# A change to a kernel

A Trainium2 kernel in raw Bass. Each change is traced through the code before it is run; then its result is given, and at the end why.

## The inputs

From the reference program:

~~~python
D_MODEL = 1024
BATCH = 1
SEQ = 1024
DEPTH = 2
DEC_BATCH = 8
DEC_SEQ = 1
PAST_LEN = 8192
PAGE_SIZE = 128
D_LRU = D_MODEL // 2
LRU_HEADS = 8
LRU_HD = D_LRU // LRU_HEADS
LRU_C = 8.0
CONV_W = 4
RET_HEADS = 4
RET_DK = D_MODEL // 16
RET_DV = 2 * RET_DK
D_RET = RET_HEADS * RET_DV
ROPE_BASE = 10000.0
SSD_HD = 64
D_SSD = D_MODEL // 2
SSD_HEADS = D_SSD // SSD_HD
SSD_GROUPS = 2
SSD_DSTATE = 128
SSD_CONV_DIM = D_SSD + 2 * SSD_GROUPS * SSD_DSTATE
D_MIX = D_LRU + D_RET + D_SSD
IN_SIZES = (D_LRU, D_LRU, RET_HEADS * RET_DK, RET_HEADS * RET_DK, D_RET, D_RET, D_SSD, SSD_CONV_DIM, SSD_HEADS)
D_IN = 2 * D_LRU + 2 * RET_HEADS * RET_DK + 2 * D_RET + D_SSD + SSD_CONV_DIM + SSD_HEADS
CHUNK = 128
D_FF = 128 * ((8 * D_MODEL // 3 + 127) // 128)
FFN_CONV_W = 3
EPS = 1e-6
kernel_name = 'hybrid_lru_retention_ssd_convffn_step'
~~~

The reference program's inputs, by name, type and shape:

~~~text
x_prompt: float32 [1, 1024, 1024]
x_sample: float32 [8, 1, 1024]
state_lru_conv: float32 [2, 8, 3, 512]
state_lru_h: float32 [2, 8, 512]
state_ret: float32 [2, 8, 4, 64, 128]
state_ssd_conv: float32 [2, 8, 3, 1024]
state_ssd: float32 [2, 8, 8, 64, 128]
state_ffn_conv: float32 [2, 8, 2, 2816]
norm_mix_g: float32 [2, 1024]
w_in: float32 [2, 1024, 4104]
lru_conv_w: float32 [2, 4, 512]
lru_conv_b: float32 [2, 512]
lru_wr: float32 [2, 8, 64, 64]
lru_br: float32 [2, 512]
lru_wi: float32 [2, 8, 64, 64]
lru_bi: float32 [2, 512]
lru_lambda: float32 [2, 512]
ret_norm_g: float32 [2, 4, 128]
ssd_conv_w: float32 [2, 4, 1024]
ssd_conv_b: float32 [2, 1024]
ssd_dt_bias: float32 [2, 8]
ssd_a_log: float32 [2, 8]
ssd_d: float32 [2, 8]
ssd_norm_g: float32 [2, 512]
w_out: float32 [2, 1536, 1024]
norm_ffn_g: float32 [2, 1024]
ffn_w_up: float32 [2, 1024, 5632]
ffn_conv_w: float32 [2, 3, 2816]
ffn_conv_b: float32 [2, 2816]
ffn_w_down: float32 [2, 2816, 1024]
norm_final_g: float32 [1024]
~~~

## The kernel

This version passes the check below. Parts that the changes do not touch are left out, as marked.

~~~python
from contextlib import ExitStack
import numpy as np
import concourse.bass as bass
from concourse import mybir
ALU = mybir.AluOpType
ACT = mybir.ActivationFunctionType
F32 = mybir.dt.float32
F32R = mybir.dt.float32r
AX_X = mybir.AxisListType.X
P = 128
D_MODEL, SEQ, DEPTH, DEC = 1024, 1024, 2, 8
PAST_LEN = 8192
# ... lines 13 to 41 left out
_consts = [("causal", 128), ("decay", 512), ("qdec", 256),
           ("kdec", 4), ("cdec", 2), ("gamma", 2)]
# ... lines 44 to 95 left out
        at, upto, done = {}, 0.0, 0.0
# ... lines 97 to 129 left out
        self.nc, self.ctx, self.before = nc, ctx, before
        self.sems, self.count, self.at, self.delta = {}, {}, {}, {}
# ... lines 132 to 136 left out
    def on(self, kind, key=None, n=1):
        self.count[kind] = self.count.get(kind, 0) + n
        self.at[kind, key] = (self.count[kind], [x for x, _ in self.loops])
        return self.sem(kind), n
    def loop(self, name, turns, var):
        return _Loop(self, name, turns, var)
    def value(self, kind, key, last=False):
# ... lines 144 to 154 left out
    def after(self, kind, key=None):
        return self.sem(kind), self.value(kind, key)
class Line:
    def __init__(self, sg, kind):
        self.sg, self.kind, self.n = sg, kind, 0
    def step(self):
        self.n += 1
        return self.sg.on(self.kind, self.n)
    def last(self):
        return self.sg.after(self.kind, self.n)
def pick(tile, base, blk, stride, off, n=1):
    if isinstance(blk, int):
        at = base + blk * stride + off
# ... lines 168 to 185 left out
def build(nc, io, ctx, before):
    sg = Signals(nc, ctx, before)
# ... lines 188 to 201 left out
    ident = sb("ident", [P, P])[:]
# ... lines 203 to 209 left out
    with ExitStack() as mixer:
        def mx(name, shape, dt=F32):
            return mixer.enter_context(nc.sbuf_tensor("sb_" + name, shape, dt))
        pt = mx("pt", [P, 6, T])
        h_hi = mx("h_hi", [P, KD, T], F32R)
        ch = mx("ch", [P, 3584])
        ev = mx("ev", [P, 2, T])
        skip2 = mx("skip2", [P, 256])
        cbm = mx("cbm", [P, 128])
        mx("gap", [P, 160])
        h_lo = mx("h_lo", [P, KD, T], F32R)
        tok = mx("tok", [P, 5, 72])
        tk = mx("tk", [P, 3, 64])
        con = mx("con", [P, NCON])
        xt2 = mx("xt2", [P, 2, T])
    p_hi = sb("p_hi", [P, 7, 4, H], F32R)
    p_lo = sb("p_lo", [P, 7, 4, H], F32R)
    fpt = sb("fpt", [P, 2, T])
    rawx = sb("rawx", [P, 1024])
    wsum = sb("wsum", [P, 512])
    tab = sb("tab", [P, T])
    ps = ctx.enter_context(nc.psum_tensor("ps", [P, 8, 512], F32))
    ab = ps[:, 4:6, :]
    abf = ab.rearrange("p a n -> p (a n)")
    def C(name, i=0, n=1):
        return con[:, CON[name] + i:CON[name] + i + n]
    def A(name, i=0, n=1):
        return par[:, COL[name] + i:COL[name] + i + n]
    T0, T1 = ch[:, 0:T], ch[:, T:2 * T]
    gate_w = ch[:, 2 * T:2 * T + 256].rearrange("p (a n) -> p a n", a=2)
    def W(c):
        return ch[:, 512 * (c % 3):512 * (c % 3) + 512]
    def xdt(c):
        return ch[:, 1536 + 640 * (c % 2):1536 + 640 * (c % 2) + 256]
    def xwl(c):
        return ch[:, 1792 + 640 * (c % 2):1792 + 640 * (c % 2) + 256]
    def btok(c):
        return ch[:, 2048 + 640 * (c % 2):2048 + 640 * (c % 2) + 128]
    St, junk = ch[:, 3072:3328], ch[:, 3328:3584]
    def skip(c):
        return ch[:, 2816:3072] if c % 2 == 0 else skip2[:]
    def kd(c):
        return ch[:, 896 * (c % 2):896 * (c % 2) + 128]
    def sT(c):
        return ch[:, 896 * (c % 2) + 128:896 * (c % 2) + 384]
# ... lines 255 to 262 stand in the diff
        return ap.rearrange("p (g n) -> p g n", g=NG)
    def cols(c):
        return slice(c * CHUNK, (c + 1) * CHUNK)
    def gc(g):
        return slice(g * TG, (g + 1) * TG)
    d = slice(SEQ, T)
    M0 = 2
    LAST_IN = RING["in", INS[-1], NG - 1]
    def xt(u):
        return pt[:, 2:4, :] if u in (2, 4) else xt2[:]
    def values_ready(u):
        r = RING["in", TILE0[UNITS[u]] + 3, NG - 1]
        return sg.after(f"p_free{r % NB}", r)
    def Y(u):
        if u == 4:
            return h_hi[:, KD - 2:KD, :], h_lo[:, KD - 2:KD, :]
        return y_hi[:], y_lo[:]
    DT = [(0, 384), (384, 384), (768, T - 768)]
    dtT = ch[:, 3072:3456]
    n0, n1 = slice(0, H), slice(H, T)
    ta, tb = tab[:, n0], tab[:, n1]
    def g2(ap):
        return ap.rearrange("p (g n) -> p g n", g=2)
    def pair_bank(b):
        return ps[:, b:b + 2, 0:HG]
    def plain_bank(n):
        return ps[:, 4:7, :] if n % 2 == 0 else ps[:, 0:3, :]
    def down_bank(n):
        return ps[:, 3:6, :] if n % 2 == 0 else ps[:, 0:3, :]
    def w_place(t, e):
        r = e % 3
        return t[:, r // 2, 512 * (r % 2):512 * (r % 2) + 512]
    def f_place(f):
        return rawx[:] if f % 3 == 2 else w_raw[:, f % 3, :]
    def f_slot(b, i):
        return i if b is None else 4 + i
    def f_loaded(layer, b, i):
        f = f_slot(b, i)
        sem, n = sg.sem(f"f_raw{f % 3}"), 16 * (f // 3 + 1)
        if b is None:
            return sem, layer * (16 * RAWS) + n
# ... lines 304 to 309 left out
        per, first, step = STEPS[kind]
# ... lines 311 to 331 left out
        at = (I1 if k < 4 else I2) * 4 * H + (k % 4) * H
# ... lines 333 to 336 left out
        step = 4 * H - TG
# ... lines 338 to 346 left out
    def parts(m):
        return [slice(0, 512), slice(512, T)] if m in (0, KD - 1) else [slice(0, T)]
# ... lines 349 to 353 left out
    def _(sp):
        def step():
            sp.sem_inc(sg.sem("sync_steps"), 1)
# ... lines 357 to 362 left out
        sp.dma_start(ident, io["con"][:, 0:P]).then_inc(*sg.on("ident_loaded", None, 16))
# ... lines 364 to 367 left out
        with sp.Fori(0, DEPTH) as layer, sg.loop("layer", DEPTH, layer):
# ... lines 369 to 449 left out
            def segments(u, c):
                if c >= 3:
                    sp.wait_ge(*sg.after("b_done", (u, c - 3)))
# ... lines 453 to 457 left out
                sp.dma_start(W(c), src.unsqueeze(0).to_broadcast([P, 512])).then_inc(*sg.on(f"seg_loaded{c % 3}", (u, c), 16))
# ... lines 459 to 469 left out
            def store_prompt_state(u):
                sp.wait_ge(*sg.after("bwork", (u, NCH - 1)))
                step()
                if u < 4:
                    sp.dma_start(io["o_ssd_p"][layer, u - 2], St).then_inc(*sg.on("small_stored", (u, 0), 16))
                else:
                    sp.dma_start(io["o_ret_p"][layer, u - 4], St[:, 0:128]).then_inc(*sg.on("small_stored", (u, 0), 16))
            def store_sample_states(u):
                sp.wait_ge(*sg.after("dec_state_done", u))
                step()
                if u < 4:
                    new = ch[:, 0:2048].rearrange("p (a n) -> p a n", a=2)
# ... lines 482 to 632 left out
    def _(pool):
        pool.wait_ge(*sg.after("ones_ready"))
        pool.nop().then_inc(sg.sem("w_split_done"), FREE)
        def hi_of(o, a, cols):
            nc.gpsimd.tensor_tensor(o, a, ones[:, 0:1].to_broadcast([P, cols]), ALU.mult).then_inc(sg.sem("w_hi_done"), 1)
# ... lines 638 to 640 left out
        with pool.Fori(0, DEPTH) as layer, sg.loop("layer", DEPTH, layer):
# ... lines 642 to 693 left out
            def split_half(q, h, n):
                s = slice(512 * h, 512 * h + 512)
# ... lines 696 to 708 left out
    def _(pe):
        mm = nc.tensor.matmul
# ... lines 711 to 716 left out
        def three(o, wh, wl, ah, al, first, last):
            mm(o, wh, ah, start=first, stop=False)
            mm(o, wh, al, start=False, stop=False)
            return mm(o, wl, ah, start=False, stop=last)
# ... lines 721 to 730 left out
        def in_piece(p):
# ... lines 732 to 737 left out
            for k in range(KD):
                c = slice(k * P, (k + 1) * P)
# ... lines 740 to 744 left out
        def out_piece(p):
# ... lines 746 to 754 left out
            for k in range(2):
                c = slice((mo % 4 * 2 + k) * P, (mo % 4 * 2 + k + 1) * P)
# ... lines 757 to 761 left out
        def first_out_pieces(u, pieces):
# ... lines 763 to 767 left out
            for k in range(2):
# ... lines 769 to 771 left out
                for o, (_, _, mo, g) in zip(banks, pieces):
                    c = slice((mo % 4 * 2 + k) * P, (mo % 4 * 2 + k + 1) * P)
                    mm(o, w_hi[:, q, c], yh[:, k, gc(g)], start=k == 0, stop=False)
                    mm(o, w_lo[:, q, c], yh[:, k, gc(g)], start=False, stop=False)
                    weights_done()
                pe.wait_ge(*(sg.after("y_split", u) if k else sg.after("y_split", (u, "half"))))
                for o, p in zip(banks, pieces):
                    c = slice((p[2] % 4 * 2 + k) * P, (p[2] % 4 * 2 + k + 1) * P)
                    ins = mm(o, w_hi[:, q, c], yl[:, k, gc(p[3])], start=False, stop=k == 1)
                    if k == 1:
                        ins.then_inc(*sg.on("p_ready", RING[p]))
        def fin_piece(p):
# ... lines 784 to 789 left out
            for k in range(4):
                yh, yl = Y(4 + k // 2)
                c = slice((mo % 2 * 4 + k) * P, (mo % 2 * 4 + k + 1) * P)
# ... lines 793 to 800 left out
                    in_piece(p)
                elif p[0] == "fin":
                    fin_piece(p)
                else:
                    out_piece(p)
        def token_sums(key, freed=None):
            for c in range(NCH + 1):
                s = slice(c * CHUNK, min((c + 1) * CHUNK, T))
                ins = mm(ps[0:s.stop - s.start, 7, c:c + 1], rstd[:, s], ones[:, 0:1], start=True, stop=True)
                if c == 0 and freed:
                    ins.then_inc(sg.sem(freed), 1)
            ins.then_inc(*sg.on("tok_sum", key))
        def spread_rstd(key):
            pe.wait_ge(*sg.after("tok_rstd", key))
            for c in range(NCH + 1):
                n = min(CHUNK, T - c * CHUNK)
                o = ps[:, 4, 400:408] if c == NCH else ps[:, (7, 3)[c // 4], (c % 4) * CHUNK:(c % 4) * CHUNK + n]
                ins = nc.tensor.transpose(o, rt[0:n, c:c + 1].to_broadcast([n, P]), ident[0:n, 0:n])
            ins.then_inc(*sg.on("tok_spread", key))
        def a_ssd(u, c):
            s, a = cols(c), 4 + c % 2
            if c == 0:
                pe.wait_ge(*sg.after("silu", (u, 3)))
                pe.wait_ge(*sg.after("y_split", u - 1))
            for n, t in enumerate((pt[:, 0, s], xt(u)[:, 0, s], xt(u)[:, 1, s])):
                nc.tensor.transpose(ps[:, a, 128 * n:128 * n + 128], t, ident)
            mm(ps[:, a, 384:512], pt[:, 0, s], pt[:, 1, s], start=True, stop=True).then_inc(*sg.on("a_done", (u, c)))
            weights_done()
        def b_ssd(u, c):
            s = cols(c)
            pe.wait_ge(*sg.after("awork", (u, c)))
            if c == 0:
                pe.wait_ge(*sg.after("gate_act", u))
            else:
                pe.wait_ge(*sg.after("bwork", (u, c - 1)))
            for h in range(4):
                mm(ps[:, 6, 64 * h:64 * h + 64], W(c)[:, 128 * h:128 * h + 128], xdt(c)[:, 64 * h:64 * h + 64],
                   start=True, stop=True)
            mm(ps[:, 6, 256:512], pt[:, 1, s], St, start=True, stop=True)
            for j in range(2):
                nc.tensor.transpose(ps[:, 7, 256 + 128 * j:384 + 128 * j], pt[:, Z0[u] + j, s], ident)
# ... lines 842 to 863 stand in the diff
            pe.wait_ge(*sg.after("vg_ready", (u, c)))
            if c > 0:
                pe.wait_ge(*sg.after("bwork", (u, c - 1)))
                pe.wait_ge(*sg.after("sq_done", (u, c - 1)))
# ... lines 868 to 875 stand in the diff
                for h in range(4):
                    v = tok[0:8, w, 56 + 4 * u + h:57 + 4 * u + h].to_broadcast([8, 64])
                    c0, r0 = 256 + 16 * w + 8 * (h // 2), 64 * (h % 2)
                    ins = mm(ab[r0:r0 + 64, 0, c0:c0 + 8], v, ident[0:8, 0:8], start=True, stop=True)
            ins.then_inc(*sg.on("dec_pe", (u, 0)))
            weights_done()
            run(PLAN[u]["d0"])
            pe.wait_ge(*sg.after("dec_exp", u))
            for k in range(2):
                pe.wait_ge(*sg.after("dec_ready", (u, k)))
                for b in range(DEC):
                    ins = nc.tensor.transpose(abf[:, b * 128:(b + 1) * 128],
                                              pt[:, k, SEQ + b:SEQ + b + 1].to_broadcast([P, P]), ident)
                ins.then_inc(*sg.on("dec_pe", (u, 1 + k)))
                run(PLAN[u][f"d{1 + k}"])
        def decode_r(u):
            run(PLAN[u]["d0"])
            pe.wait_ge(*sg.after("bwork", (u, NCH - 1)))
            pe.wait_ge(*sg.after("v_wide", u))
            for b in range(DEC):
                n = slice(b * 128, (b + 1) * 128)
                ins = nc.tensor.transpose(abf[:, n], raw[:, 1, n], ident)
                weights_done()
            ins.then_inc(*sg.on("dec_pe", (u, 1)))
            run(PLAN[u]["d1"])
            pe.wait_ge(*sg.after("dec_state_done", u))
            for b in range(DEC):
                ins = mm(ab[:, 0, 2 * b:2 * b + 2], raw[:, 0, b * 128:(b + 1) * 128], qs[:, b, :], start=True, stop=True)
            ins.then_inc(*sg.on("dec_pe", (u, 2)))
            run(PLAN[u]["d2"])
        def tail(u):
            pe.wait_ge(*sg.after("ys_ready", u))
            if u >= 4:
                pe.wait_ge(*sg.after("sq_done", (u, NCH - 1)))
            turned = [xt(u)[:, 0, d], xt(u)[:, 1, d]]
            if u >= 4:
                turned += [pt[:, Z0[u], d], pt[:, Z0[u] + 1, d]]
            for n, t in enumerate(turned):
                ins = nc.tensor.transpose(ps[0:8, 6, 128 * n:128 * n + 128], t, ident)
            ins.then_inc(*sg.on("ys_turned", u))
            run(PLAN[u]["t"])
# ... lines 917 to 919 left out
            for j in range(2):
                ins = mm(o[:, 8 * j:8 * j + 8], s_y[:, 128 * j:128 * j + 128], ident[0:8, 0:8], start=True, stop=True)
            ins.then_inc(*sg.on("p_ready", r))
            for j in range(2):
                pe.wait_ge(*sg.after("scaled", (u, j)))
                for c in range(NCH):
                    a = 4 + 2 * j + c // 4
                    ins = nc.tensor.transpose(ps[:, a, 128 * (c % 4):128 * (c % 4) + 128], xt(u)[:, j, cols(c)], ident)
                ins.then_inc(*sg.on("turned", (u, j)))
            weights_done()
        def gates(u, n):
# ... lines 931 to 941 left out
            for q in range(2):
                h = slice(64 * q, 64 * q + 64)
                ins = mm(ps[:, b0 + q, 0:TG], gate_w[h, j, :], pt[h, XC[u] + j, gc(g)], start=True, stop=True)
# ... lines 945 to 947 left out
        for _ in range(20):
            mm(ps[:, 3, 0:128], ones[:], ones[:], start=True, stop=True)
        with pe.Fori(0, DEPTH) as layer, sg.loop("layer", DEPTH, layer):
            def tile_k(bank0, q, k, last):
                w = slice(k * P, (k + 1) * P)
# ... lines 953 to 978 left out
            for k in range(KD):
                for g, (c0, n) in enumerate(DT):
                    ins = mm(ps[32 * g:32 * g + 8, 3, 0:n], A("wdt", 8 * k, 8), x[:, k, c0:c0 + n],
# ... lines 982 to 990 left out
            for c in range(NCH + 1):
                g, n = c // 3, min(CHUNK, T - c * CHUNK)
                q = slice(32 * g, 32 * g + 8)
                o = ps[0:n, 4 + g, 8 * (c % 3):8 * (c % 3) + 8]
                ins = mm(o, dtT[q, c % 3 * CHUNK:c % 3 * CHUNK + n], ident[q, 32 * g:32 * g + 8], start=True, stop=True)
# ... lines 996 to 998 left out
            for u in range(2):
                at = PLAN[u]
                if u == 1:
                    pe.wait_ge(*sg.after("da_ready"))
                    pe.wait_ge(*sg.after("sig", (0, 2 * NG - 1)))
                    mm(ps[:, 7, 128:192], C("causal", 0, 128), tok[:, 1, 0:64], start=True, stop=True)
                    mm(ps[:, 7, 192:256], ones[:], tok[:, 1, 0:64], start=True, stop=True).then_inc(*sg.on("cum_done"))
                run(at["pre"])
                if u == 1:
                    pe.wait_ge(*sg.after("cum_copied"))
                    mm(ps[0:64, 6, 0:128], tok[:, 2, 0:64], ident, start=True, stop=True).then_inc(*sg.on("cumT_done"))
# ... lines 1010 to 1037 left out
            def product(b, bank0, e, panel):
# ... lines 1039 to 1041 left out
                for kk in range(4):
                    w = slice(kk * P, (kk + 1) * P)
                    for g in range(2):
                        n = slice(HG * g, HG * g + HG)
# ... lines 1046 to 1048 left out
            def plain_tile(j):
# ... lines 1050 to 1052 left out
                for k in range(KD):
# ... lines 1054 to 1058 left out
                    w = slice(k % 4 * P, k % 4 * P + P)
# ... lines 1060 to 1095 left out
            def down_piece(b, p, e, at, ys):
# ... lines 1097 to 1102 left out
                for k in range(n):
                    w = slice((at + k) * P, (at + k + 1) * P)
# ... lines 1105 to 1137 left out
        for c in range(NCH + 1):
            s = slice(c * CHUNK, min((c + 1) * CHUNK, T))
            ins = mm(ps[0:s.stop - s.start, 3, c:c + 1], ev[:, 1, s], ones[:, 0:1], start=True, stop=True)
        ins.then_inc(*sg.on("tok_sum", "last"))
        pe.wait_ge(sg.sem("d_free"), DEPTH * DOWNS + M0)
        for _ in range(4):
            mm(ps[:, 4, 0:128], ones[:], ones[:], start=True, stop=True)
        pe.wait_ge(*sg.after("tok_rstd", "last"))
        for c in range(NCH + 1):
            n = min(CHUNK, T - c * CHUNK)
            o = ps[:, c // 4, (c % 4) * CHUNK:(c % 4) * CHUNK + n]
            ins = nc.tensor.transpose(o, rt[0:n, c:c + 1].to_broadcast([n, P]), ident[0:n, 0:n])
# ... lines 1150 to 1152 left out
    def _(act):
        af = nc.scalar.activation
        line = Line(sg, "act_line")
# ... lines 1156 to 1161 left out
        def part(m, g, key):
            af(h_hi[:, m, :], x[:, m, :], ACT.Identity, scale=gain(m, g)).then_inc(*sg.on("h_hi", (key, m)))
# ... lines 1164 to 1191 left out
        def tap_s(u, j):
# ... lines 1193 to 1197 left out
            af(tile, raw[:, j % 2, 3:T + 3], ACT.Identity, bias=A("ssd_b", t),
               scale=A("ssd_w", 4 * t + 3)).then_inc(*sg.on("tap", (u, j)))
        def tap_l(u, j):
            t = 2 * u + j
            act.wait_ge(*sg.after(f"raw_loaded{j}", (u, j)))
            af(pt[:, XC[u] + j, :], raw[:, j, 3:T + 3], ACT.Identity, bias=A("lru_b", t),
# ... lines 1204 to 1232 left out
        def square_s(u, c):
            act.wait_ge(*sg.after("bwork", (u, c)))
            if c > 0:
                act.wait_ge(*line.last())
            af(junk.rearrange("p (j n) -> p j n", j=2), xt(u)[:, :, cols(c)], ACT.Square,
               accum_out=ss[:, c:c + 1]).then_inc(*line.step())
        def copy_vg(u, c):
            act.wait_ge(*sg.after("a_done", (u, c)))
            if c >= 2:
                act.wait_ge(*sg.after("bwork", (u, c - 2)))
            af(vg(c), ps[:, 7, :], ACT.Identity).then_inc(*sg.on("vg_ready", (u, c)))
        def widen_values(u):
            act.wait_ge(*sg.after("rope_done", u))
            act.wait_ge(*values_ready(u))
            for h in range(2):
                wide = raw[:, 1, 0:1024].rearrange("p (b h n) -> p b h n", b=DEC, h=2)[:, :, h, :]
                ins = af(wide, xt(u)[:, h, d].unsqueeze(2).to_broadcast([P, DEC, 64]), ACT.Identity)
            ins.then_inc(*sg.on("v_wide", u))
        def square_r(u, c):
            act.wait_ge(*sg.after("o_gated", (u, c)))
            if c > 0:
                act.wait_ge(*sg.after("sq_done", (u, c - 1)))
            for h in range(2):
                ins = af(junk[:, 128 * h:128 * h + 128], ps[:, 6, 128 * h:128 * h + 128], ACT.Square,
                         accum_out=ss[:, 2 * c + h:2 * c + h + 1])
            ins.then_inc(*sg.on("sq_done", (u, c)))
        def tail(u):
            act.wait_ge(*sg.after("sy_ready", u))
            if u < 4:
                act.wait_ge(*line.last())
                af(junk[0:8, :], ps[0:8, 6, 0:256], ACT.Square, accum_out=ss[0:8, 8:9]).then_inc(*sg.on("ss_done", u))
            else:
                act.wait_ge(*sg.after("sq_done", (u, NCH - 1)))
                for h in range(2):
                    ins = af(junk[0:8, 128 * h:128 * h + 128], ps[0:8, 6, 128 * h:128 * h + 128], ACT.Square,
                             accum_out=ss[0:8, 16 + h:17 + h])
                ins.then_inc(*sg.on("ss_done", u))
            act.wait_ge(*sg.after("rr_ms", u))
            n = NCH + 1 if u < 4 else 2 * NCH + 2
            af(rr[:, 0:n], rr[:, 0:n], ACT.Sqrt).then_inc(*sg.on("rr_root", u))
            if u == 2:
                tap_s(3, 0)
                tap_s(3, 1)
            y_free(u)
            yh, _ = Y(u)
            g = A("ssd_g", 2 * u - 4, 2) if u < 4 else A("ret_g", 2 * (u - 4), 2)
            r = RING["tail", u]
            act.wait_ge(*sg.after("p_ready", r))
            for j in range(2):
                ins = af(yh[:, j, d], ps[:, r % NB, 8 * j:8 * j + 8], ACT.Identity, scale=g[:, j:j + 1])
            ins.then_inc(*sg.on("y_hi", (u, 2)))
            for j in range(2):
# ... lines 1285 to 1297 stand in the diff
        act.wait_ge(sg.sem("w_raw0"), 16)
        af(w_hi[:, 0, :], w_raw[:, 0, :], ACT.Identity).then_inc(*sg.on("first_hi", 0))
        act.wait_ge(*sg.after("gains_loaded"))
        for m in range(KD):
            if m == 5:
                act.wait_ge(sg.sem("w_raw1"), 16)
                af(w_hi[:, 1, :], w_raw[:, 1, :], ACT.Identity).then_inc(*sg.on("first_hi", 1))
            act.wait_ge(*sg.after(f"x_loaded{m}"))
            part(m, 0, "start")
        for m in range(KD):
            square(m, "start")
        with act.Fori(0, DEPTH) as layer, sg.loop("layer", DEPTH, layer):
            act.wait_ge(*sg.after("par_loaded"))
            af(rgc[:, :, 0], A("lam", 0, 4), ACT.Abs).then_inc(*line.step())
            act.wait_ge(*line.last())
            af(rgc[:, :, 1], rgc[:, :, 0], ACT.Exp, scale=-1.0).then_inc(*sg.on("lam_exp"))
            af(small[:, 0:8], A("a_log", 0, 8), ACT.Exp).then_inc(*sg.on("a_exp"))
            af(gf[:], gains[:, bass.ds((layer * 2 + 1) * KD, KD)], ACT.Identity).then_inc(*sg.on("gf_ready"))
            act.wait_ge(sg.sem("h_split"), layer * KD + KD)
            act.wait_ge(*sg.after("sums_done"))
            act.wait_ge(*sg.after("t0_ready"))
            af(g3(ev[:, 0, :]), ps[:, 4:7, 0:TG], ACT.Identity).then_inc(*sg.on("t0_free"))
            act.wait_ge(*sg.after("t1_ready"))
            af(g3(ev[:, 1, :]), ps[:, 0:3, 0:TG], ACT.Identity).then_inc(*sg.on("t1_free"))
            root("mix")
            act.wait_ge(*sg.after("dt_done"))
            for g, (_, n) in enumerate(DT):
                q = slice(32 * g, 32 * g + 8)
                ins = af(dtT[q, 0:n], ps[q, 3, 0:n], ACT.Identity)
            ins.then_inc(*sg.on("dt_taken"))
            act.wait_ge(*sg.after("tok_spread", "mix"))
            af(rstd[:, 512:1024], ps[:, 3, :], ACT.Identity).then_inc(*sg.on("rstd_half"))
            tap_l(0, 0)
            tap_l(0, 1)
            act.wait_ge(*sg.after("dt_in"))
            af(tok[:, 3, :], tok[:, 2, :], ACT.Abs).then_inc(*line.step())
            act.wait_ge(*line.last())
            af(tok[:, 3, :], tok[:, 3, :], ACT.Exp, scale=-1.0).then_inc(*sg.on("dt_exp"))
            for u in range(2):
                if u == 1:
                    tap_l(1, 0)
# ... lines 1339 to 1344 left out
                    af(tok[0:64, 3:5, 0:64], ps[0:64, 6, 0:128].rearrange("p (a n) -> p a n", a=2),
                       ACT.Identity).then_inc(*sg.on("cumT_ready"))
                    act.wait_ge(*sg.after("small_stored", (0, 1)))
                    act.wait_ge(*sg.after("y_split", 0))
                for j in range(2):
                    t = 2 * u + j
                    for g in range(NG):
# ... lines 1352 to 1354 left out
                        for q in range(2):
                            h, o = slice(64 * q, 64 * q + 64), slice(64 * (1 - q), 64 * (1 - q) + 64)
# ... lines 1357 to 1379 left out
                for j in range(2):
                    act.wait_ge(*sg.after("y_done", (u, j)))
                    af(y_hi[:, j, :], pt[:, 4 + j, :], ACT.Identity).then_inc(*sg.on("y_hi", (u, j)))
# ... lines 1383 to 1412 left out
            for u in range(4, 6):
# ... lines 1414 to 1422 left out
                if u == 4:
                    act.wait_ge(*sg.after("bwork", (4, NCH - 1)))
# ... lines 1425 to 1431 left out
            def hi_row(m):
                af(h_row(p_hi, m), x[:, m, :].rearrange("p (a n) -> p a n", a=2), ACT.Identity,
                   scale=gf[:, m:m + 1]).then_inc(*sg.on("pn_hi", ("h", m)))
            def hi_t(panel, kk, t):
# ... lines 1436 to 1438 left out
                af(p_hi[:, panel, kk, :], t, ACT.Identity).then_inc(*sg.on("pn_hi", (panel, kk)))
# ... lines 1440 to 1443 left out
            def hi(b, e, ahead=0):
# ... lines 1445 to 1470 left out
                af(w_place(w_hi, e if b is None else e + 2), src, ACT.Identity).then_inc(sg.sem("f_hi"), 1)
# ... lines 1472 to 1484 left out
            def scale_t1(kk):
                act.wait_ge(*sg.after("pn_t", (I5, kk)))
                af(ta, ta, ACT.Identity, scale=gf[:, kk:kk + 1]).then_inc(*sg.on("pn_s", kk))
# ... lines 1488 to 1500 left out
            def copy_p1(b, pair, ahead=0):
# ... lines 1502 to 1505 left out
                af(g2(ta), pair_bank(P1_BANK[pair]), ACT.Identity).then_inc(sg.sem("f_copy"), 1)
            def tap(b, blk, tag, j):
                act.wait_ge(*seen("f_gate", layer, b, j + 1))
                wt = A_dyn(blk, j)
                af(fpt[:, j, :], raw[:, j, 2:T + 2], ACT.Identity, bias=wt[3],
# ... lines 1511 to 1514 left out
            def y_part(b, yh, n, j):
                act.wait_ge(*seen("f_y", layer, b, n + j + 1))
                af(yh[:, j, :], raw[:, j, 2:T + 2], ACT.Identity).then_inc(sg.sem("f_yhi"), 1)
# ... lines 1518 to 1593 left out
    def _(dve):
        v = nc.vector
        line = Line(sg, "dve_line")
        stt = v.scalar_tensor_tensor
# ... lines 1598 to 1607 left out
        def part(m, g, key):
            dve.wait_ge(*sg.after("h_hi", (key, m)))
            gp = gains[:, bass.ds(g * KD + m, 1)] if not isinstance(g, int) else gains[:, g * KD + m:g * KD + m + 1]
            stt(h_lo[:, m, :], x[:, m, :], gp, h_hi[:, m, :].bitcast(F32),
# ... lines 1612 to 1647 left out
        def conv(dst, src, w, prev, between=((), ())):
            v.tensor_tensor(dst[:, SEQ:T], dst[:, SEQ:T], prev, ALU.add)
            for k in range(3):
                ins = stt(dst[:, 0:SEQ], src[:, k:k + SEQ], w(k), dst[:, 0:SEQ], ALU.mult, ALU.add)
# ... lines 1652 to 1654 left out
                    dve.wait_ge(*line.last())
            return ins
        def conv_s(u, j):
            t = 4 * (u - 2) + j
            tile = pt[:, j, :] if j < 2 else xt(u)[:, j - 2, :]
            if j < 2:
                dve.wait_ge(*sg.after(f"raw_loaded{j}", (u, j)))
                v.memset(raw[:, j, 0:3], 0.0).then_inc(*line.step())
                dve.wait_ge(*line.last())
            dve.wait_ge(*sg.after("tap", (u, j)))
            conv(tile, raw[:, j % 2, :], lambda k: A("ssd_w", 4 * t + k),
                 A("ssd_prev", 24 * t, 8)).then_inc(*sg.on("conv_done", (u, j)))
        def conv_l(u, j, between=((), ())):
            t = 2 * u + j
            dve.wait_ge(*sg.after(f"raw_loaded{j}", (u, j)))
            v.memset(raw[:, j, 0:3], 0.0).then_inc(*line.step())
            dve.wait_ge(*line.last())
            dve.wait_ge(*sg.after("tap", (u, j)))
            conv(pt[:, XC[u] + j, :], raw[:, j, :], lambda k: A("lru_w", 4 * t + k),
                 A("lru_prev", 24 * t, 8), between).then_inc(*sg.on("conv_done", (u, j)))
        def rope_cos(u, j):
            dve.wait_ge(*sg.after("cos_loaded", u))
            dve.wait_ge(*sg.after("sin_loaded", u))
            if j == 0:
                dve.wait_ge(*sg.after("q_loaded", (u, 3)))
            else:
                dve.wait_ge(*sg.after("k_loaded", (u, 3)))
            sc = 1.0 if j == 0 else RET_DK ** -0.5
            stt(raw[:, j, 0:T], raw[:, j, 0:T], sc, T1, ALU.mult, ALU.mult)
        def rope_sin(u, j):
            sc = 1.0 if j == 0 else RET_DK ** -0.5
            stt(pt[:, j, :], pt[:, j, :], sc, T0, ALU.mult, ALU.mult).then_inc(*line.step())
        def rope_sum(u, j):
            dve.wait_ge(*line.last())
            ins = v.tensor_tensor(pt[:, j, :], pt[:, j, :], raw[:, j, 0:T], ALU.add)
            if (u, j) in ((4, 1), (5, 0)):
                ins.then_inc(*sg.on("rope_done", u))
                dve.wait_ge(*sg.after("rope_done", u))
            else:
                ins.then_inc(*sg.on("rope_half", u))
        def rope(u, j):
# ... lines 1696 to 1708 stand in the diff
            return tk[:, n, 8 * c + 4 * u - 8:8 * c + 4 * u - 4]
        def a_work_s(u, c):
            a = 4 + c % 2
            dve.wait_ge(*sg.after("a_done", (u, c)))
            if c >= 1:
                dve.wait_ge(*sg.after("awork", (u, c - 1)))
            v.tensor_tensor(cbm[:], ps[:, a, 384:512], C("causal", 0, 128), ALU.mult).then_inc(*line.step())
            v.tensor_copy(btok(c), ps[:, a, 0:128])
            xT = heads(ps[:, a, 128:384], 4)
            dt = tok[:, 0, 8 * c + 4 * u - 8:8 * c + 4 * u - 4]
            v.tensor_tensor(heads(xdt(c), 4), xT, dt.unsqueeze(2).to_broadcast([P, 4, 64]), ALU.mult)
            if c >= 2:
                dve.wait_ge(*sg.after("bwork", (u, c - 2)))
            v.tensor_tensor(heads(skip(c), 4), xT, A("ssd_dh", 4 * u - 8, 4).unsqueeze(2).to_broadcast([P, 4, 64]),
                            ALU.mult)
            v.tensor_tensor(heads(xwl(c), 4), xT, tk_of(0, u, c).unsqueeze(2).to_broadcast([P, 4, 64]), ALU.mult)
            dve.wait_ge(*sg.after("seg_exp", (u, c)))
            dve.wait_ge(*line.last())
            v.tensor_tensor(heads(W(c), 4), heads(W(c), 4), cbm[:].unsqueeze(1).to_broadcast([P, 4, 128]),
                            ALU.mult).then_inc(*sg.on("awork", (u, c)))
        def b_work_s(u, c):
            dve.wait_ge(*sg.after("b_done", (u, c)))
            t = xwl(c)
            v.tensor_tensor(heads(t, 4), heads(ps[:, 6, 256:512], 4),
                            tk_of(1, u, c).unsqueeze(2).to_broadcast([P, 4, 64]), ALU.mult)
            v.tensor_tensor(skip(c), skip(c), ps[:, 6, 0:256], ALU.add)
            v.tensor_tensor(heads(St, 4), heads(St, 4), tk_of(2, u, c).unsqueeze(2).to_broadcast([P, 4, 64]),
                            ALU.mult).then_inc(*line.step())
            dve.wait_ge(*line.last())
            v.tensor_tensor(t, t, skip(c), ALU.add).then_inc(*line.step())
            v.tensor_tensor(St, St, ps[:, 7, 0:256], ALU.add)
            dve.wait_ge(*line.last())
# ... lines 1741 to 1772 stand in the diff
            at = PLAN[u]
            dve.wait_ge(*sg.after("bwork", (u, NCH - 1)))
            dve.wait_ge(*sg.after("dec_pe", (u, 0)))
            xd = small[:, 32:48].rearrange("p (j b) -> p j b", j=2)
            v.tensor_tensor(xd, ab[:, 0, 256:272].rearrange("p (j b) -> p j b", j=2), xt(u)[:, :, d],
                            ALU.mult).then_inc(*sg.on("dec_ready", (u, 0)))
            dve.wait_ge(*sg.after("dec_loaded", u))
            rf = raw[:].rearrange("p a n -> p (a n)")[:, 0:2048].rearrange("p (j b n) -> p j b n", j=2, b=DEC)
            new = ch[:, 0:2048].rearrange("p (j b n) -> p j b n", j=2, b=DEC)
            bbc = abf.rearrange("p (b n) -> p b n", b=DEC)
            dve.wait_ge(*sg.after("dec_exp", u))
            for j in range(2):
                ed = small[:, 16 + 8 * j:24 + 8 * j].unsqueeze(2).to_broadcast([P, DEC, 128])
                v.tensor_tensor(rf[:, j], rf[:, j], ed, ALU.mult)
            run(at["d0"])
            dve.wait_ge(*sg.after("dec_pe", (u, 1)))
            for j in range(2):
                xb = xd[:, j].unsqueeze(2).to_broadcast([P, DEC, 128])
                ins = v.tensor_tensor(new[:, j], bbc, xb, ALU.mult)
            ins.then_inc(*sg.on("dec_ready", (u, 1)))
            dve.wait_ge(*sg.after("dec_ready", (u, 1)))
            for j in range(2):
                ins = v.tensor_tensor(new[:, j], rf[:, j], new[:, j], ALU.add)
            ins.then_inc(*sg.on("dec_state_done", u))
            run(at["d1"])
            dve.wait_ge(*sg.after("dec_state_done", u))
            dve.wait_ge(*sg.after("dec_pe", (u, 2)))
            for j in range(2):
                ins = v.tensor_tensor(rf[:, j], new[:, j], bbc, ALU.mult)
            ins.then_inc(*sg.on("states_read", u))
            dve.wait_ge(*sg.after("states_read", u))
            v.tensor_reduce(small[:, 48:64].rearrange("p (j b) -> p j b", j=2), rf, AX_X, ALU.add).then_inc(*sg.on("rows_free", u))
            dve.wait_ge(*sg.after("rows_free", u))
            for j in range(2):
                o = xt(u)[:, j, d]
                ins = stt(o, o, A("ssd_d", 2 * u - 4 + j), small[:, 48 + 8 * j:56 + 8 * j], ALU.mult, ALU.add)
            ins.then_inc(*line.step())
            dve.wait_ge(*line.last())
            dve.wait_ge(*sg.after("gate_act", u))
            v.tensor_tensor(xt(u)[:, :, d], xt(u)[:, :, d], pt[:, Z0[u]:Z0[u] + 2, d],
                            ALU.mult).then_inc(*sg.on("ys_ready", u))
            run(at["d2"])
        def decode_r(u):
            at, g = PLAN[u], u - 4
            run(at["d0"])
            dve.wait_ge(*sg.after("bwork", (u, NCH - 1)))
# ... lines 1819 to 1822 left out
            for h in range(2):
                q = slice(64 * h, 64 * h + 64)
                v.tensor_copy(qs[q, :, h], pt[q, 0, d])
            v.tensor_tensor(raw[:, 1, 0:1024].rearrange("p (b n) -> p b n", b=DEC),
                            abf.rearrange("p (b n) -> p b n", b=DEC),
                            pt[:, 1, d].unsqueeze(2).to_broadcast([P, DEC, 128]), ALU.mult).then_inc(*line.step())
            dve.wait_ge(*line.last())
            stt(raw[:, 0, 0:1024], raw[:, 0, 0:1024], C("gamma", g), raw[:, 1, 0:1024], ALU.mult,
# ... lines 1831 to 1836 left out
        def tail(u):
# ... lines 1838 to 1851 left out
            rs = rr[0:8, 8:9].to_broadcast([8, 2]) if u < 4 else rr[0:8, 16:18]
            v.tensor_tensor(heads(s_y, 2), heads(s_y, 2), rs.unsqueeze(2).to_broadcast([8, 2, 128]),
                            ALU.mult).then_inc(*sg.on("scaled", (u, "s")))
            left = at["t"]
            for j in range(2):
# ... lines 1857 to 1859 left out
                o = heads(xt(u)[:, j, 0:SEQ], NCH)
                ro = rr[:, 0:NCH] if u < 4 else rr[:, 0:2 * NCH].rearrange("p (c h) -> p c h", h=2)[:, :, j]
                v.tensor_tensor(o, o, ro.unsqueeze(2).to_broadcast([P, NCH, 128]), ALU.mult).then_inc(*sg.on("scaled", (u, j)))
# ... lines 1863 to 1871 left out
            for j in range(2):
                ins = stt(yl[:, j, d], ps[:, r % NB, 8 * j:8 * j + 8], g[:, j:j + 1], yh[:, j, d].bitcast(F32),
# ... lines 1874 to 1879 left out
            for j in range(2):
                dve.wait_ge(*sg.after("y_hi", (u, j)))
                hi = yh[:, j, 0:SEQ].rearrange("p (a n) -> p a n", a=2)
                ins = stt(yl[:, j, 0:SEQ].rearrange("p (a n) -> p a n", a=2), ps[:, 4 + 2 * j:6 + 2 * j, :], g[:, j:j + 1],
# ... lines 1884 to 1916 left out
        with dve.Fori(0, DEPTH) as layer, sg.loop("layer", DEPTH, layer):
# ... lines 1918 to 1922 left out
            v.tensor_tensor(A("wdt", 0, 64).rearrange("p (k h) -> p k h", h=SSD_H),
                                 A("wdt", 0, 64).rearrange("p (k h) -> p k h", h=SSD_H),
                                 gains[:, bass.ds(layer * (2 * KD), KD)].unsqueeze(2).to_broadcast([P, KD, SSD_H]),
                                 ALU.mult).then_inc(*sg.on("wdt_ready"))
            for kind, tiles in (("ssd", 8), ("lru", 4)):
                pv = A(kind + "_prev", 0, 24 * tiles).rearrange("p (t k b) -> p t k b", t=tiles, k=3)
                w = A(kind + "_w", 0, 4 * tiles).rearrange("p (t f) -> p t f", f=4)[:, :, 0:3]
                v.tensor_tensor(pv, pv, w.unsqueeze(3).to_broadcast([P, tiles, 3, DEC]), ALU.mult).then_inc(*line.step())
# ... lines 1931 to 1933 left out
            def log1p(e, s, s2, p):
# ... lines 1935 to 1944 left out
                for n in (15, 13, 11, 9, 7, 5, 3):
                    stt(p, p, 1.0 / n, s2, ALU.add, ALU.mult).then_inc(*line.step())
                    dve.wait_ge(*line.last())
                stt(p, p, 1.0, s, ALU.add, ALU.mult).then_inc(*line.step())
# ... lines 1949 to 1971 left out
            for g in range(NG):
                n = 3 if g < 2 else 2
                o = tok[:, 2, 24 * g:24 * g + 8 * n].rearrange("p (c h) -> p c h", h=8)
                ins = v.tensor_tensor(o, ps[:, 4 + g, 0:8 * n].rearrange("p (c h) -> p c h", h=8),
                                      rt[:, 3 * g:3 * g + n].unsqueeze(2).to_broadcast([P, n, 8]), ALU.mult)
            ins.then_inc(*line.step())
            stt(tok[0:8, 2, 64:72], ps[0:8, 6, 16:24], rt[0:8, 8:9], bias[0:8], ALU.mult, ALU.add)
            dve.wait_ge(*line.last())
            o = tok[:, 2, 0:64].rearrange("p (c h) -> p c h", h=8)
            v.tensor_tensor(o, o, bias.unsqueeze(1).to_broadcast([P, 8, 8]), ALU.add).then_inc(*sg.on("dt_in"))
# ... lines 1982 to 1988 left out
            stt(tok[:, 1, :].rearrange("p (c h) -> p c h", h=8), tok[:, 0, :].rearrange("p (c h) -> p c h", h=8),
                     -1.0, small[:, 0:8].unsqueeze(1).to_broadcast([P, 9, 8]), ALU.mult, ALU.mult).then_inc(*sg.on("da_ready"))
# ... lines 1991 to 1993 left out
            for u in range(2):
# ... lines 1995 to 2017 left out
                for j in range(2):
                    dve.wait_ge(*sg.after("r_square", (u, j)))
                    stt((T0, T1)[j], pt[:, xc + j, :], 1.0, (T0, T1)[j], ALU.add,
# ... lines 2021 to 2048 left out
            for u in range(2, 6):
# ... lines 2050 to 2078 left out
                if u < 4:
                    v.memset(St, 0.0).then_inc(*line.step())
# ... lines 2081 to 2114 left out
            def lo_row(m):
                dve.wait_ge(*sg.after("pn_hi", ("h", m)))
                stt(h_row(p_lo, m), x[:, m, :].rearrange("p (a n) -> p a n", a=2), gp(m), h_row(p_hi, m).bitcast(F32),
# ... lines 2118 to 2122 left out
            def panels(kk):
# ... lines 2124 to 2126 left out
                stt(tb, x[:, 4 + kk, n1], gp(4 + kk), ta, ALU.mult, ALU.subtract).then_inc(*sg.on("pn_t", (I6, kk)))
                dve.wait_ge(*sg.after("pn_t", (I6, kk)))
                stt(fourths[kk], x[:, 4 + kk, n0], gp(4 + kk), tb, ALU.mult, ALU.subtract).then_inc(*sg.on("pn_t", (I4, kk)))
                lo_t(I5, kk, ta)
                dve.wait_ge(*sg.after("pn_lo", (I5, kk)))
                stt(ta, x[:, kk, n0], gp(kk), tb, ALU.mult, ALU.subtract).then_inc(*sg.on("pn_t", (I7, kk)))
# ... lines 2133 to 2195 left out
            def conv_gate(blk, tag, j):
                dve.wait_ge(*sg.after("ffn_tap", (tag, j)))
                for k in range(2):
                    w = pick(par, COL["ffn_w"], blk, 6, 3 * j + k)
                    pv = pick(par, COL["ffn_prev"], blk, 32, 16 * j + 8 * k, 8)
                    stt(fpt[:, j, 0:SEQ], raw[:, j, k:k + SEQ], w, fpt[:, j, 0:SEQ], ALU.mult,
                        ALU.add).then_inc(*line.step())
                    dve.wait_ge(*line.last())
                    ins = stt(fpt[:, j, SEQ:T], pv, w, fpt[:, j, SEQ:T], ALU.mult, ALU.add)
# ... lines 2205 to 2320 left out
        stt(rt[:, 0:NCH], ps[:, 3, 0:NCH], 1.0 / D_MODEL, rt[:, 0:NCH], ALU.mult, ALU.add)
        stt(rt[0:DEC, NCH:NCH + 1], ps[0:DEC, 3, NCH:NCH + 1], 1.0 / D_MODEL, rt[0:DEC, NCH:NCH + 1], ALU.mult,
# ... lines 2323 to 2326 left out
        for m in range(KD):
            gp = gains[:, 2 * DEPTH * KD + m:2 * DEPTH * KD + m + 1]
            for n, s in enumerate(parts(m)):
                if m == 0:
                    dve.wait_ge(*sg.after("spread", n))
                stt(out_tile(m)[:, s], x[:, m, s], gp, wide[:, s], ALU.mult, ALU.mult).then_inc(*sg.on("y_ready", (m, n)))
    return sg
def constants():
# ... lines 2335 to 2343 left out
    for h in range(RET_H):
        con[:, CON["decay"] + h * 128:CON["decay"] + (h + 1) * 128] = \
            np.where(causal, np.exp(-(i[:, None] + 1.0) * log_g[h]), 0)
        con[:, CON["kdec"] + h] = np.exp((CHUNK - 1.0 - i) * log_g[h])
        rows = slice(64 * (h % 2), 64 * (h % 2) + 64)
        c = CON["qdec"] + 128 * (h // 2)
        con[rows, c:c + 128] = np.exp((i + 1.0) * log_g[h])[None, :]
        con[rows, CON["cdec"] + h // 2] = np.exp(CHUNK * log_g[h])
# ... lines 2352 to 2370 left out
def lay_out(i):
# ... lines 2372 to 2453 left out
    for l in range(L):
        for t in range(4):
            for q in range(2):
                s = slice(64 * q, 64 * q + 64)
# ... lines 2458 to 2481 left out
        at = np.argsort(order)
# ... lines 2483 to 2512 left out
    before = program(bacc.Bacc("TRN2", target_bir_lowering=False, num_devices=1, dynamic_dma_scratch_size=1024), arrays, None)
# ... lines 2514 to 2517 left out
~~~

## The check

Each version is built for the chip and then run in the instruction-level simulator with its race detector on. The run must end, and the outputs must be finite and agree with the reference within bounds. A version can fail by a data race, a semaphore race, a deadlock, NaN or inf, wrong values, a read of memory that it has not written, or a refusal by the build. The simulator fills memory that was never written with NaN and refuses most reads of bytes that still belong to an earlier tile.

## Change 1, to the kernel above

~~~diff
--- before.py
+++ after.py
@@ -255,8 +255,7 @@
     def vg(c):
         return ch[:, 896 * (c % 2) + 384:896 * (c % 2) + 896]
     def qd(c):
-        return ch[:, 1792 + 256 * (c % 3):2048 + 256 * (c % 3)]
-    qm = ch[:, 2560:2816]
+        return ch[:, 1792 + 128 * (c % 3):1920 + 128 * (c % 3)]
     qs = small[:, 32:48].rearrange("p (b h) -> p b h", h=2)
     s_y, s_g = ch[0:8, 2432:2688], ch[0:8, 2176:2432]
     def g3(ap):
@@ -842,22 +841,26 @@
             mm(ps[:, 7, 0:256], btok(c), xwl(c), start=True, stop=True).then_inc(*sg.on("b_done", (u, c)))
             weights_done()
         def a_ret(u, c):
-            s, a = cols(c), 4 + c % 2
+            s = cols(c)
             if c == 0:
                 pe.wait_ge(*values_ready(u))
                 pe.wait_ge(*sg.after("gate_act", u))
                 pe.wait_ge(*sg.after("y_split", u - 1))
             else:
                 pe.wait_ge(*sg.after("vg_ready", (u, c - 1)))
+                pe.wait_ge(*sg.after("awork", (u, c - 1)))
                 if c >= 2:
                     pe.wait_ge(*sg.after("bwork", (u, c - 2)))
             for n, t in enumerate((xt(u)[:, 0, s], xt(u)[:, 1, s], pt[:, Z0[u], s], pt[:, Z0[u] + 1, s])):
                 nc.tensor.transpose(ps[:, 7, 128 * n:128 * n + 128], t, ident)
             if c == 0:
                 pe.wait_ge(*sg.after("rope_done", u))
-            nc.tensor.transpose(ps[:, a, 0:128], pt[:, 1, s], ident)
+            nc.tensor.transpose(ps[:, 4, 0:128], pt[:, 1, s], ident)
             pe.wait_ge(*sg.after("qd_ready", (u, c)))
-            mm(ps[:, a, 128:384], pt[:, 1, s], qd(c), start=True, stop=True).then_inc(*sg.on("a_done", (u, c)))
+            for h in range(2):
+                q = slice(64 * h, 64 * h + 64)
+                ins = mm(ps[:, 4 + h, 128:256], pt[q, 1, s], qd(c)[q, :], start=True, stop=True)
+            ins.then_inc(*sg.on("a_done", (u, c)))
             weights_done()
         def b_ret(u, c):
             pe.wait_ge(*sg.after("awork", (u, c)))
@@ -868,8 +871,12 @@
             for h in range(2):
                 n = slice(128 * h, 128 * h + 128)
                 mm(ps[:, 6, n], sT(c)[:, n], vg(c)[:, n], start=True, stop=False)
-                mm(ps[:, 6, n], qd(c)[:, n], St[:, 0:128], start=False, stop=True)
-            mm(ps[:, 6, 256:512], kd(c), vg(c)[:, 0:256], start=True, stop=True).then_inc(*sg.on("b_done", (u, c)))
+                q = slice(64 * h, 64 * h + 64)
+                mm(ps[:, 6, n], qd(c)[q, :], St[q, 0:128], start=False, stop=True)
+            for h in range(2):
+                q = slice(64 * h, 64 * h + 64)
+                ins = mm(ps[q, 6, 256:384], kd(c)[:, q], vg(c)[:, 128 * h:128 * h + 128], start=True, stop=True)
+            ins.then_inc(*sg.on("b_done", (u, c)))
             weights_done()
         def decode_s(u):
             for w in range(2):
@@ -1285,13 +1292,6 @@
                 act.wait_ge(*sg.after("turned", (u, j)))
                 af(yh[:, j, 0:SEQ].rearrange("p (a n) -> p a n", a=2), ps[:, 4 + 2 * j:6 + 2 * j, :], ACT.Identity,
                    scale=g[:, j:j + 1]).then_inc(*sg.on("y_hi", (u, j)))
-                if u == 4 and j == 0:
-                    next_mask()
-        def next_mask():
-            for h in range(2):
-                q = slice(64 * h, 64 * h + 64)
-                ins = af(qm[q, 128 * h:128 * h + 128], C("qdec", 128, 128)[q], ACT.Identity)
-            ins.then_inc(*sg.on("v_wide", "mask"))
         act.dma_start(x[:, 0, :], io["x"][0]).then_inc(*sg.on("x_loaded0", None, 16))
         act.wait_ge(*sg.after("ones_ready"))
         af(rgc[:, 0, 0:1], ones[:, 0:1], ACT.Square)
@@ -1696,13 +1696,6 @@
             rope_cos(u, j)
             rope_sin(u, j)
             rope_sum(u, j)
-        def masked_queries(u):
-            v.memset(qm, 0.0).then_inc(*line.step())
-            dve.wait_ge(*line.last())
-            for h in range(2):
-                q = slice(64 * h, 64 * h + 64)
-                ins = v.tensor_copy(qm[q, 128 * h:128 * h + 128], C("qdec", 128 * (u - 4), 128)[q])
-            ins.then_inc(*line.step())
         def heads(ap, n):
             return ap.rearrange("p (h i) -> p h i", h=n)
         def tk_of(n, u, c):
@@ -1741,32 +1734,24 @@
             v.tensor_tensor(xt(u)[:, :, cols(c)], heads(t, 2), heads(ps[:, 7, 256:512], 2),
                             ALU.mult).then_inc(*sg.on("bwork", (u, c)))
         def queries(u, c):
-            v.tensor_tensor(heads(qd(c), 2), heads(qm, 2), pt[:, 0, cols(c)].unsqueeze(1).to_broadcast([P, 2, 128]),
-                            ALU.mult).then_inc(*sg.on("qd_ready", (u, c)))
+            v.tensor_tensor(qd(c), C("qdec", 128 * (u - 4), 128), pt[:, 0, cols(c)], ALU.mult).then_inc(*sg.on("qd_ready", (u, c)))
         def first_queries(u):
-            if u == 4:
-                masked_queries(u)
-            else:
-                dve.wait_ge(*sg.after("v_wide", "mask"))
             dve.wait_ge(*sg.after("small_stored", (u - 1, 0)))
             v.memset(St[:, 0:128], 0.0).then_inc(*line.step())
             dve.wait_ge(*line.last())
             queries(u, 0)
             queries(u, 1)
         def a_work_r(u, c):
-            a, g = 4 + c % 2, u - 4
+            g = u - 4
             dve.wait_ge(*sg.after("a_done", (u, c)))
-            v.tensor_tensor(heads(kd(c), 2), heads(ps[:, a, 0:128], 2),
+            v.tensor_tensor(heads(kd(c), 2), heads(ps[:, 4, 0:128], 2),
                             C("kdec", 2 * g, 2).unsqueeze(2).to_broadcast([P, 2, 64]), ALU.mult)
-            v.tensor_tensor(sT(c), ps[:, a, 128:384], C("decay", 256 * g, 256), ALU.mult).then_inc(*sg.on("awork", (u, c)))
+            v.tensor_tensor(heads(sT(c), 2), ps[:, 4:6, 128:256], heads(C("decay", 256 * g, 256), 2), ALU.mult).then_inc(*sg.on("awork", (u, c)))
         def b_work_r(u, c):
             dve.wait_ge(*sg.after("b_done", (u, c)))
             dve.wait_ge(*sg.after("vg_ready", (u, c)))
-            for h in range(2):
-                q = slice(64 * h, 64 * h + 64)
-                ins = stt(St[q, 0:128], St[q, 0:128], C("cdec", u - 4)[q], ps[q, 6, 256 + 128 * h:384 + 128 * h], ALU.mult,
-                          ALU.add)
-            ins.then_inc(*sg.on("bwork", (u, c)))
+            stt(St[:, 0:128], St[:, 0:128], C("cdec", u - 4), ps[:, 6, 256:384], ALU.mult,
+                ALU.add).then_inc(*sg.on("bwork", (u, c)))
             v.tensor_tensor(xt(u)[:, :, cols(c)], heads(ps[:, 6, 0:256], 2), heads(vg(c)[:, 256:512], 2),
                             ALU.mult).then_inc(*sg.on("o_gated", (u, c)))
         def decode_s(u):
~~~

### Trace

1. Hunks in order.
- `qd(c)` shrinks from 256 to 128 columns, at `ch` 1792, 1920 and 2048; `qm` is removed.
- `a_ret` moves scores to `ps[:, 4 + h, 128:256]` with 64-row operands, moves the key transpose to bank 4 always, and adds a wait on `awork (u, c-1)`.
- `b_ret` uses 64-row `qd` and `St` operands into bank 6. The state product becomes two 64-partition outputs at `ps[q, 6, 256:384]`.
- ACT loses `next_mask` and its `v_wide "mask"` increment.
- DVE loses `masked_queries` and the wait on the mask. `queries` multiplies `qdec` by `pt` directly.
- `a_work_r` reads banks 4 and 5 at once. `b_work_r` makes one state update over 128 partitions.

2. `qd` values. `constants` writes `con[rows, c:c + 128]` with `rows = 64 * (h % 2)` and `c = qdec + 128 * (h // 2)`. `C("qdec", 128 * (u - 4), 128)` therefore holds head 0's decay on rows 0-63 and head 1's on rows 64-127. The output, constant and `pt[:, 0, cols(c)]` are all [128, 128] in SBUF. Old `qm` held the same numbers with the other head's half zeroed, so a 64-row contraction gives the same sum as the old 128-row one.

3. `qd` addresses: slots 1792-1920, 1920-2048 and 2048-2176.
- `vg(1)` ends at 896+896 = 1792, and `s_g` starts at 2176, so neither overlaps.
- `T1` is `ch[:, 1032:2064]`. Could `qd(1)`, now wholly inside it, spoil rope's table or meet the next load? Old `qd(0)` covered 1792-2048 and was written immediately before `qd(1)` on DVE. New slots 0 and 1 together are exactly that range, so the writes of `first_queries` touch no `T1` byte that its old first write did not, and they issue no earlier than it.
- `qd(2)` at 2048-2176 touches 16 columns of `T1`. Its u=4 uses are chunks 2 and 5. The table load for u=5 also covers `vg(1)`, which chunk 7 needs, so it must follow chunk 7 in any case. The load itself is in omitted lines.
- The sample-state source `ch[:, 0:2048]` of u=3 covers the same bytes as old `qd(0)`. No new exposure appears.

4. Reuse of a `qd` slot. The ring stays modulo 3: chunk 3 takes chunk 0's slot, and chunk 6 does so again. The readers are `a_ret(c)` and `b_ret(c)`; the latter ends in `b_done`, on which `b_work_r(c)` waits. At u=5, slots 0 and 1 were last read by chunks 6 and 7, and `b_work_r(4, 7)` waited on `b_done (4, 7)` on the same DVE queue. The removed mask wait is not needed for these bytes. Its purpose, the mask in `qm`, goes with the buffer.

5. Removed waits and counts. `v_wide` goes from three increments a layer to two. Are later thresholds stale? `on` does `self.count[kind] = self.count.get(kind, 0) + n` and records the key; `after` derives the value from that record, so `sg.after("v_wide", 5)` renumbers. The removed `line.step()` pair leaves the later `line.last()` reading the new number. In `first_queries`, `dve.wait_ge(*sg.after("small_stored", (u - 1, 0)))` still guards the `St` memset, followed by its step and wait.
RAW of `pt[:, 0]` in `queries`: `rope_sum` waits on `rope_done` after (4, 1) and (5, 0), which closes the rope writes for that unit.

6. `a_ret` operands. `pt[q, 1, s]` is 64x128 stationary and `qd(c)[q, :]` is 64x128 moving, both starting at partition 0 or 64; the output is 128x128. `gates` has the same form with `gate_w[h, j, :]` and `pt[h, ...]`. The two row tiles may run together, and the Trainium skill's PSUM page says different row tiles may not access one bank at the same time. Here h=0 writes bank 4 and h=1 bank 5, so no collision follows. The key transpose also uses bank 4, but it contracts all 128 rows. Only the h=1 matmul carries `a_done`; the TensorE page states that matmuls complete in program order, so h=0 and the transposes are covered.

7. Bank 5 at c=0 is new: it was first written at c=1. The previous user is the tail's `turned`, with banks `4 + 2 * j + c // 4`, that is 4-7. ACT reads these for `yh` and DVE for `yl`. `pe.wait_ge(*sg.after("y_split", u - 1))` at c=0 precedes any write and already protected banks 4 and 7. For j=0 the readers take `ps[:, 4:6, :]`, so bank 5 has the same readers as bank 4. That question closes.

8. Bank reuse over chunks. At c=1, PE writes banks 4 and 5 again; the DVE readers are both operations of `a_work_r(0)`. The second carries `awork (u, 0)`, and the new `pe.wait_ge(*sg.after("awork", (u, c - 1)))` stands before the transposes. DVE is FIFO, so the `kd` read precedes the second operation. c=4 waits on `awork (u, 3)` and c=7 on `awork (u, 6)`. After c=7, `decode_r` writes `abf` only after `bwork (u, 7)`, which follows `b_done (u, 7)` and hence `awork (u, 7)`.

9. Does the new wait deadlock? The DVE and PE loop bodies are omitted, so only the dependencies can be checked. `awork (u, c-1)` needs `a_done (u, c-1)`, issued before `a_ret(c)`. If DVE puts `b_work_r(c-2)` ahead of it, that needs `b_ret(c-2)`, which already precedes `a_ret(c)` because of `bwork (u, c - 2)`. `qd_ready` for chunks 0 and 1 is given by `first_queries`. ACT's `copy_vg(c-1)` needs `a_done (u, c-1)` as before. No cycle appears among the printed lines; the order in the omitted loops is not shown.

10. `b_ret` in bank 6 is the riskiest place: are two row tiles writing one bank at once? The order is full K=128 for h=0, rows 0-63 for h=0, full K=128 for h=1, rows 64-127 for h=1, then two full-K state products. Between the two half-row matmuls stands `mm(ps[:, 6, n], sT(c)[:, n], ...)`, which occupies every row group, so the halves are not adjacent. The skill's measured collision is between different row tiles of one tiling mode overlapping in time; a full-row matmul shares rows with each half.
Accumulation: the h=0 start sets the bits, then the half-row matmul adds on the same 128 partitions and columns. The h=1 start clears the bank's bits, but the h=0 group is finished and keeps its data. The state products start with columns 256-384; each clears only its two quadrants and accumulates nothing later.

11. State product: `kd(c)[:, q]` is 128x64 stationary, output partitions are 0-63 or 64-127, and N=128. Column tiles may share a bank on disjoint partitions. Row block h holds head h's keys times head h's values, exactly the blocks the old `stt` picked from `256 + 128 * h`. The new `stt` reads `ps[:, 6, 256:384]`, all 128 rows of which the two matmuls wrote. `cdec` column `u - 4` holds each head on its own rows. One tensor input is in PSUM, which is legal.
Bank 6 at the next chunk: `bwork`, then `sq_done`, which follows `o_gated`; these waits remain in `b_ret`.

12. `a_work_r` shapes: `ps[:, 4:6, 128:256]` is [128, 2, 128], and both `heads(sT(c), 2)` and the `decay` slice match. Head h lies in bank 4+h and meets decay columns 128h to 128h+128. One PSUM input is legal, and both banks are written under `a_done`. `sT` columns stay where `b_ret` reads them.

13. Weighing: no fault follows from the printed lines. The riskiest access is the shared bank 6 under alternating half-row matmuls, closed by the full-row matmul between them. The next is banks 4 and 5 each chunk, closed by the `awork (u, c - 1)` wait. The residue is the omitted loop order. The forecast is that the version passes.

Verdict before the run: it passes the check (chance of passing: 85 in 100).

### Result

The version failed with a data race.

~~~text
PsumBankConflict: PSUM bank conflict (core 0): PE WRITE(ps) and the earlier PE WRITE(ps) both use PSUM bank 6, partitions 0-31, and nothing orders them: the earlier instruction is PE instruction #2842 and engine PE is only synchronized with PE instructions through #2833. PSUM collision: two Tensor Engine matmuls from different row tiles (stationary operands at SBUF partitions 0 and 64, tiling mode 64x128) write the same PSUM bank quadrant (partitions 0-127 and 0-127) without ordering. The PE array runs different row tiles of one tiling mode concurrently; on trn2 this is NRT error 1004 (PSUM_COLLISION) at 4 or more fp32 columns per matmul and silently wrong sums at 1-2 columns.
Prior Instruction I-5435 :  PE Matmult out=[dt.float32@ps_set+3072:[[4096, 128], [1, 128]]] in=[dt.float32@sb_ch_set+3072:[[3584, 64], [1, 128]], dt.float32@sb_ch_set+1792:[[3584, 64], [1, 128]]] start_tensor_calc=False stop_tensor_calc=True tile_size=(64, 128) tile_position=(0, 0) 
Current Instruction I-5437 :  PE Matmult out=[dt.float32@ps_set+3200:[[4096, 128], [1, 128]]] in=[dt.float32@sb_ch_set+232448:[[3584, 64], [1, 128]], dt.float32@sb_ch_set+231168:[[3584, 64], [1, 128]]] start_tensor_calc=False stop_tensor_calc=True tile_size=(64, 128) tile_position=(64, 0) 
~~~

## Trying a fix

The message names two PE writes to `ps` bank 6, both with tile size 64x128. I-5435 writes at offset 3072 (columns 0-127) from row position 0, and I-5437 at 3200 (columns 128-255) from row position 64. They are the changed `mm(ps[:, 6, n], qd(c)[q, :], St[q, 0:128], ...)` for `h` 0 and 1. Step 10 took the full-row `sT` matmul between them for a barrier, but it carries no wait. The earlier half is #2842, while PE is synchronized only through #2833. A completion wait between the halves is needed, and bank 6 and its readers can stay. The score halves already use banks 4 and 5. The state products both contract all 128 rows, so neither place has the slip.

~~~diff
--- before.py
+++ after.py
@@ -873,5 +873,9 @@
                 mm(ps[:, 6, n], sT(c)[:, n], vg(c)[:, n], start=True, stop=False)
                 q = slice(64 * h, 64 * h + 64)
-                mm(ps[:, 6, n], qd(c)[q, :], St[q, 0:128], start=False, stop=True)
+                if h == 1:
+                    pe.wait_ge(*sg.after("b_done", (u, c, "half")))
+                ins = mm(ps[:, 6, n], qd(c)[q, :], St[q, 0:128], start=False, stop=True)
+                if h == 0:
+                    ins.then_inc(*sg.on("b_done", (u, c, "half")))
             for h in range(2):
                 q = slice(64 * h, 64 * h + 64)
~~~

The first half signals its own completion and PE waits for it before the second, so the row tiles are ordered. The signal reuses `b_done`, which needs no new semaphore; `on` and `after` renumber the final increments. The extra increment of chunk c follows `bwork` of chunk c-1, and hence the earlier DVE wait. The wait depends only on an issued matmul, so it adds no deadlock. Omitted uses of `b_done` or a hidden later fault remain the risks. Chance of passing: 86 in 100.

The patched version passed the check.

The run confirms that the completion wait on `b_done` between the two halves closes the conflict in bank 6 and adds no deadlock; the patched version was not run on a chip. The patch cures the fault and keeps the 64-row operands, the 128-column `qd` and the removal of `qm`. PE now holds the second half until the first completes. That no left-out line counts on `b_done` was a guess.

## Why change 1 failed

The rule is on the PSUM page of the Trainium skill and in the message: different row tiles may not access one bank at the same time, and software must order them. Disjoint columns do not help.

Before the change both products with `St` contracted all 128 rows, from partition 0, so there was no second row tile and queue order was enough.

On a chip, overlapping row tiles give error 1004 at this width, by page and message; whether the intervening full-row matmul would keep them apart was not run.

The trace in hindsight. Step 10 went wrong. It asked the right question, "are two row tiles writing one bank at once?", and closed it with a full-K matmul that "occupies every row group, so the halves are not adjacent". That such a matmul orders the tiles on either side was assumed; the PSUM page leaves the synchronization to software. Step 6 applied the rule correctly to the scores, where `4 + h` gives separate banks; the same test on `ps[:, 6, n]` fails.

Step 13 named bank 6 the riskiest access but repeated the false closing.

Step 4 says a slot's readers are `a_ret` and `b_ret`, and that the latter ends in `b_done`; that is right for the ring. Step 11's use of column tiles in bank 6 stands: the patched version keeps those lines.

To carry over. When a matmul is cut to part of the contraction rows, list each pair of one tiling mode with different stationary start partitions that writes the same PSUM bank quadrant, and require a wait or an explicit drain between them, or separate banks; a full-row matmul in between did not count as ordering here.
